# A change to a kernel

A Trainium2 kernel in Tile. Each change is traced through the code before it is run; then its result is given, and at the end why.

## The inputs

From the reference program:

~~~python
D_MODEL = 1024
BATCH = 1
SEQ = 512
DEPTH = 1
GRID_W = 64
HEAD_DIM = 64
NA_HEADS = 8
NA_KH_MAX = 8
NA_KW = 16
NA_QBLK = 16
NA_BAND = 2 * NA_KW
NA_W = NA_HEADS * HEAD_DIM
GQA_HEADS = 8
GQA_KV_HEADS = 2
GQA_QBLK = 128
ROPE_THETA = 10000.0
GQA_Q_W = GQA_HEADS * HEAD_DIM
GQA_KV_W = GQA_KV_HEADS * HEAD_DIM
MEM_TOKENS = 256
MEM_HEADS = 4
MEM_HEAD_DIM = 128
MEM_W = MEM_HEADS * MEM_HEAD_DIM
N_BRANCH = 3
BRANCH_WIDTH = 512
GATE_W = N_BRANCH * D_MODEL
IN_W = 3 * NA_W + GQA_Q_W + 2 * GQA_KV_W + MEM_W + GATE_W
N_EXPERTS = 16
EC_CAPACITY_FACTOR = 2
D_FF_EXPERT = 1024
LN_EPS = 1e-5
RMS_EPS = 1e-6
DN_ALPHA = (2 * DEPTH) ** 0.25
DN_BETA = (8 * DEPTH) ** -0.25
NEG_INF = -1e30
kernel_name = "hybrid_natten_gqa_mem_ec_moe_deepnorm"
_drawn_inputs = setup_inputs
def setup_inputs(seed: int = 0) -> dict:
    key = jax.random.key(seed)
    ks = jax.random.split(key, 20)
    def nrm(k, shape, scale):
        return jax.random.normal(k, shape, jnp.float32) * scale
    return {
        "x": nrm(ks[0], (BATCH, SEQ, D_MODEL), 1.0),
        "mem": nrm(ks[1], (BATCH, MEM_TOKENS, D_MODEL), 1.0),
        "w_in": nrm(ks[2], (DEPTH, D_MODEL, IN_W), D_MODEL ** -0.5),
        "b_gate": nrm(ks[3], (DEPTH, GATE_W), 0.1),
        "na_rpb": nrm(ks[4], (DEPTH, NA_HEADS, 2 * NA_KH_MAX - 1, 2 * NA_KW - 1), 0.05),
        "gqa_q_gain": 1.0 + nrm(ks[5], (DEPTH, HEAD_DIM), 0.1),
        "gqa_k_gain": 1.0 + nrm(ks[6], (DEPTH, HEAD_DIM), 0.1),
        "w_mem_kv": nrm(ks[7], (DEPTH, D_MODEL, 2 * MEM_W), D_MODEL ** -0.5),
        "w_branch": nrm(ks[8], (DEPTH, N_BRANCH, BRANCH_WIDTH, D_MODEL), BRANCH_WIDTH ** -0.5),
        "w_out": nrm(ks[9], (DEPTH, D_MODEL, D_MODEL), D_MODEL ** -0.5 * DN_BETA),
        "ln1_g": 1.0 + nrm(ks[10], (DEPTH, D_MODEL), 0.1),
        "ln1_b": nrm(ks[11], (DEPTH, D_MODEL), 0.02),
        "w_router": nrm(ks[12], (DEPTH, D_MODEL, N_EXPERTS), D_MODEL ** -0.5),
        "w_gate_up": nrm(ks[13], (DEPTH, N_EXPERTS, D_MODEL, 2 * D_FF_EXPERT), D_MODEL ** -0.5),
        "w_down": nrm(ks[14], (DEPTH, N_EXPERTS, D_FF_EXPERT, D_MODEL), D_FF_EXPERT ** -0.5 * DN_BETA),
        "ln2_g": 1.0 + nrm(ks[15], (DEPTH, D_MODEL), 0.1),
        "ln2_b": nrm(ks[16], (DEPTH, D_MODEL), 0.02),
    }
def setup_inputs(seed=0):
    import zlib
    import numpy as np
    out = dict(_drawn_inputs(seed))
    spreads = {}
    factors = {'b_gate': 8.0,
     'na_rpb': 26.693,
     'gqa_q_gain': 8.0,
     'gqa_k_gain': 8.0,
     'ln1_b': 2.799,
     'ln2_b': 2.869}
    for name, (base, spread) in spreads.items():
        noise = np.random.default_rng([zlib.crc32(name.encode()), seed]).standard_normal(out[name].shape)
        drawn = base * np.exp(spread * noise) if base else spread * noise
        out[name] = __import__('jax').numpy.asarray(drawn.astype(out[name].dtype))
    for name, factor in factors.items():
        out[name] = (out[name] * factor).astype(out[name].dtype)
    return out
~~~

## The kernel

This version passes the check below. Parts that the changes do not touch are left out, as marked.

~~~python
import math
from contextlib import ExitStack
import concourse.bass as bass
import concourse.tile as tile
from concourse import mybir
from concourse.masks import make_identity
from concourse._compat import with_exitstack
F32 = mybir.dt.float32
F32R = mybir.dt.float32r
F16 = mybir.dt.float16
I32 = mybir.dt.int32
AF = mybir.ActivationFunctionType
ALU = mybir.AluOpType
AX = mybir.AxisListType
PSUM = bass.MemoryType.PSUM
P = 128
D = 1024
S = 512
KD = 8
NT = 4
NEXP = 16
CAP = 64
DN_ALPHA = 2.0 ** 0.25
LN_EPS = 1e-5
RMS_EPS = 1e-6
NEG = -1e30
RSQRT_SEED = float(0x5F3759DF)
RSQRT_SEED_NEG = float(0x5F3759DF - (1 << 30) - (1 << 22))
N_UNITS = 74
RING = ("E0", "A2", "A3", "A0", "A1", "B0", "B1", "A8", "P", "PT", "A4", "raw", "G0a", "G0b", "G1a", "N", "X", "lo", "A7", "G1b", "Ma",
        "Mb", "VS", "bf")
ONCE = ("G1a", "G1b", "lo")
LEAVE = {"VS": 9, "bf": 9, "Mb": 11}
# ... lines 34 to 40 stand in the diff
def layer_kernel(ctx: ExitStack, tc: tile.TileContext, xt, xn, first0, wu, bgate, rpb, gains, wrt,
                 lnp, lnt, wgu, wdn, csn, nmask, tri, iota, out, dbg=None):
    nc = tc.nc
    dbg = dbg or {}
    def dump(name, ap):
        if name in dbg:
            nc.sync.dma_start(dbg[name], ap)
    cp = ctx.enter_context(tc.tile_pool(name="cp", bufs=1))
    rp = ctx.enter_context(tc.tile_pool(name="rp", bufs=1))
    sp = ctx.enter_context(tc.tile_pool(name="sp", bufs=4))
    ps = ctx.enter_context(tc.tile_pool(name="ps", bufs=1, space=PSUM))
    ctx.enter_context(tc.manual_schedule())
    def R(tag, shape, name, dt=F32, bufs=None):
        return rp.tile(shape, dt, name=name, tag=tag, bufs=bufs)
    PS_BUFS = {"mm": 3, "S0": 1, "S1": 1, "T0": 1, "T1": 1, "Y": 1}
    class Halves:
        def __init__(self, a, b):
            self.t = (a, b)
        def __getitem__(self, ix):
            k = ix[1]
            if isinstance(k, slice):
                h = k.start // 4
                k = slice(k.start - 4 * h, k.stop - 4 * h)
            else:
                h, k = divmod(k, 4)
            return self.t[h][(ix[0], k) + tuple(ix[2:])]
    def RH(tag, name, dt=F32R):
        return Halves(*(R(tag + c, [P, 4, S], name + c, dt) for c in "ab"))
    turn = {"S": 0, "T": 0}
    def PB(tag, name, shape=(P, 512), ix=None):
        if tag in turn:
            if ix is None:
                ix = turn[tag]
                turn[tag] = 1 - ix
            tag += str(ix)
        return ps.tile(list(shape), F32, name=name, tag=tag, bufs=PS_BUFS[tag])
    def small(shape, name, dt=F32, bufs=2):
        return sp.tile(shape, dt, name=name, tag=name, bufs=bufs)
    def hi_lo(hi, lo, src):
        nc.scalar.copy(hi, src)
        nc.vector.tensor_tensor(lo, src, hi.bitcast(F32), op=ALU.subtract)
    def rsqrt(y, v, hv, a):
        rsqrt_seed(y, v, hv)
        rsqrt_steps(y, hv, a)
    def rsqrt_seed(y, v, hv):
        nc.vector.tensor_scalar(y.bitcast(I32), v.bitcast(I32), -0.5, RSQRT_SEED, op0=ALU.mult, op1=ALU.add)
        nc.vector.tensor_scalar(hv, v, -0.5, None, op0=ALU.mult)
    def rsqrt_steps(y, hv, a):
        for _ in range(3):
            nc.vector.tensor_tensor(a, y, y, op=ALU.mult)
            nc.vector.tensor_tensor(a, a, hv, op=ALU.mult)
            nc.vector.scalar_tensor_tensor(y, a, 1.5, y, op0=ALU.add, op1=ALU.mult)
    def rsqrt_col(var, scale):
        v, hv, y, a = (small([P, 1], n) for n in ("rq_v", "rq_h", "rq_y", "rq_a"))
        nc.gpsimd.tensor_scalar(v, var, scale, LN_EPS, op0=ALU.mult, op1=ALU.add)
        nc.gpsimd.tensor_scalar(hv, v, -0.5, None, op0=ALU.mult)
        nc.gpsimd.tensor_scalar(y.bitcast(I32), v.bitcast(I32), -0.5, RSQRT_SEED, op0=ALU.mult, op1=ALU.add)
        for _ in range(3):
            nc.gpsimd.tensor_scalar(a, y, hv, y, op0=ALU.mult, op1=ALU.mult)
            nc.gpsimd.tensor_scalar(y, a, 1.5, y, op0=ALU.add, op1=ALU.mult)
        return y
    twins = {}
    def twin(tag, dt=F32):
        if tag not in twins:
            twins[tag] = [R(tag, [P, 2, 1024], f"{tag}_twin", dt), 0]
        t = twins[tag]
        t[1] += 1
        return t[0][:, (t[1] - 1) % 2]
    def hi_tile(i):
        return R(("hi", "hiB", "hi3")[i % 3], [P, 1024], f"whi{i}", F32R)
    class Stream:
        AHEAD_DMA = 2
        def __init__(self):
            self.nd = 0
            self.ns = 0
            self.used = 0
            self.raw = {}
            self.hl = {}
        def _dma(self):
            i = self.nd
            if 2 <= i < 10:
                if i % 2 == 0:
                    self.wide = R(("A7", "A8", "B0", "B1")[i // 2 - 1], [P, 2, 1024], f"raw{i}")
                t = self.wide[:, i % 2]
            else:
                t = twin("raw")
# ... lines 127 to 131 left out
        def _split(self):
# ... lines 133 to 136 left out
            if i in HOMES:
                both = R(HOMES[i], [P, 2, 1024], f"whl{i}", F32R)
# ... lines 139 to 145 left out
        def prefetch(self, n=2):
            while self.ns < min(N_UNITS, self.used + n):
                self._split()
            while self.nd < min(N_UNITS, self.ns + self.AHEAD_DMA):
# ... lines 150 to 156 left out
    def lo_tile(i):
        if i % 3 == 2:
            return R("lo2", [P, 1024], f"wlo{i}", F32R)
        return twin("lo", F32R)
    after = {}
    ws = Stream()
    fr = [R(t, [P, 2, 768], f"first{j}") for j, t in enumerate(("A2", "Ma"))]
    fh = [R(t, [P, 2, 768], f"firsth{j}", F32R) for j, t in enumerate(("A3", "E0"))]
# ... lines 165 to 195 left out
    warm = PB("Y", "warm")
# ... lines 197 to 246 left out
    ST = {}
    def g_mem():
        ST["A5"] = R("A5", [P, 2, 1024], "mkzs")
        ST["A6"] = R("A6", [P, 2, 1024], "mvzs")
        mk = R("bf", [P, 2, 4, 256], "mkT", F32R)
        mv = ST["A6"][:, 0].rearrange("p (m f) -> p m f", m=2)
        qm = [R(t, [P, 4, S], f"qmT{t}", F32R) for t in ("A2", "Ma")]
        ST.update(mkT=mk, mv=mv, qmT=qm)
# ... lines 255 to 356 left out
    def g_gqa():
        kk = R("A7", [P, 4, S], "kk", F32R)
        b1t = R("B1", [P, 2, 1024], "vgt")
        vg = b1t[:, 0, :512].rearrange("p (m f) -> p m f", m=NT)
        ST.update(khh=kk[:, 0:2], klo=kk[:, 2:4], vg=vg, qs=(R("A4", [P, 4, S], "qs0", F32R), R("A8", [P, 4, S], "qs1", F32R)),
                  rope=(R("VS", [P, 1024], "ropesq"), b1t[:, 1]), zr=R("B0", [P, 2, 1024], "ropeout"))
        for q in range(3):
            us = ws.take(2)
            zs = ST["A5" if q % 2 else "A6"][:, 1, :512 if q == 0 else 1024].rearrange("p (m c) -> p m c", m=NT)
# ... lines 366 to 432 left out
                    nc.gpsimd.tensor_tensor(macc[:, j], macc[:, j], tmp, op=ALU.add)
            if pre:
                yield from pre(jp)
    def g_na_qk(hp):
        if hp == 0:
            ST["nqk"] = R("A0", [P, 4, S], "nqk", F32R)
            ST["nklo"] = R("A1", [P, 2, S], "nklo", F32R)
        st, klo = ST["nqk"], ST["nklo"]
        for i in range(2):
            u, = ws.take()
            ws.prefetch()
            acc = PB("mm", f"nqk{hp}{i}")
            t_unit(acc, u, xh, xl)
            yield
            for h in range(2):
                hb = 64 * h
                lb = 64 - hb
                src = acc[hb:hb + 64]
                if i == 0:
                    q = st[:, h]
                    nc.scalar.activation(q[hb:hb + 64], src, AF.Copy, scale=0.125)
                    nc.vector.scalar_tensor_tensor(q[lb:lb + 64], src, 0.125, q[hb:hb + 64].bitcast(F32),
                                                   op0=ALU.mult, op1=ALU.subtract)
                else:
                    k = st[:, 2 + h]
                    nc.scalar.copy(k[hb:hb + 64], src)
                    nc.scalar.copy(k[lb:lb + 64], src)
                    for o in (hb, lb):
                        nc.vector.tensor_tensor(klo[o:o + 64, h], src, k[o:o + 64].bitcast(F32), op=ALU.subtract)
    def g_na_gates():
        sg = [R("A4", [P, 4, S], "sg0"), R("A7", [P, 4, S], "sg1")]
        ST["sg"] = sg
        for j in range(8):
            ev = gate_piece(0, j, sg[j // 4][:, j % 4])
            yield
            ev()
    def recip_norm(pt, sm, heads):
        rc = small([P, 2], "rc")
        nc.vector.reciprocal(rc, sm)
        for h in range(2):
            nc.vector.tensor_scalar(heads(h), heads(h), rc[:, h:h + 1], None, op0=ALU.mult)
    class MemUnit:
        GROUP = 1
        def __init__(self, hp, m):
            self.hp, self.m = hp, m
        def S(self):
            self.s = PB("S", f"ms{self.hp}{self.m}", (P, 2, 256))
            for h in range(2):
                hh = 2 * self.hp + h
                qh, ql = (t[:, hh, self.m * P:(self.m + 1) * P] for t in ST["qmT"])
                kh, kl = (ST["mkT"][:, i, hh] for i in range(2))
                nc.tensor.matmul(self.s[:, h], qh, kh, start=True, stop=False)
                nc.tensor.matmul(self.s[:, h], qh, kl, start=False, stop=False)
                nc.tensor.matmul(self.s[:, h], ql, kh, start=False, stop=True)
        def soft(self):
            self.p = twin("P")[:, :512].rearrange("p (h c) -> p h c", h=2)
            nm = small([P, 2], "nm")
            self.sm = small([P, 2], "sm")
            nc.vector.tensor_reduce(nm, self.s, axis=AX.X, op=ALU.max, negate=True)
            for h in range(2):
                nc.scalar.activation(self.p[:, h], self.s[:, h], AF.Exp, bias=nm[:, h:h + 1],
                                     accum_out=self.sm[:, h:h + 1])
        def norm(self):
            recip_norm(self.p, self.sm, lambda h: self.p[:, h])
        def T(self):
            self.t = PB("T", f"mt{self.hp}{self.m}", (P, 4, P))
            for i in range(4):
                nc.tensor.transpose(self.t[:, i], self.p[:, i // 2, (i % 2) * P:(i % 2 + 1) * P], ident)
        def tev(self):
            self.pt = twin("PT")[:, :512].rearrange("p (k c) -> p k c", k=4)
            nc.vector.tensor_copy(self.pt, self.t)
        def PV(self, _):
            self.y = PB("Y", f"my{self.hp}{self.m}", (P, 2, P))
            for h in range(2):
                hh = 2 * self.hp + h
                for kc in range(2):
                    nc.tensor.matmul(self.y[:, h], ST["mv"][:, kc, hh * P:(hh + 1) * P], self.pt[:, 2 * h + kc],
                                     start=(kc == 0), stop=(kc == 1))
        def yev(self, _):
            yh, yl = ST["y2"]
# ... lines 513 to 519 stand in the diff
            self.s = []
            for h in range(2):
                g = self.hp // 2
                tok = slice(self.m * P, (self.m + 1) * P)
                q = ST["qs"][g][:, 2 * (self.hp % 2) + h, tok]
                s = PB("S", f"gs{self.hp}{self.m}{h}")
                nc.tensor.matmul(s, q, ST["khh"][:, g], start=True, stop=False)
                nc.tensor.matmul(s, q, ST["klo"][:, g], start=False, stop=True)
                self.s.append(s)
        def soft(self):
            self.p = twin("P").rearrange("p (h c) -> p h c", h=2)
            self.sm = small([P, 2], "sm")
            nm = small([P, 2], "nm")
            for h in range(2):
                nc.vector.tensor_reduce(nm[:, h:h + 1], self.s[h], axis=AX.X, op=ALU.max, negate=True)
                nc.scalar.activation(self.p[:, h], self.s[h], AF.Exp, bias=nm[:, h:h + 1],
                                     accum_out=self.sm[:, h:h + 1])
        def norm(self):
            recip_norm(self.p, self.sm, lambda h: self.p[:, h])
        def T(self):
            self.t = []
            for h in range(2):
                t = PB("T", f"gt{self.hp}{self.m}{h}", (P, 4, P))
                for kc in range(4):
# ... lines 544 to 550 stand in the diff
            self.y = PB("Y", f"gy{self.hp}{self.m}")
            kvh = self.hp // 2
            for j, u in enumerate(group):
                for kc in range(4):
                    for h in range(2):
                        nc.tensor.matmul(self.y[h * 64:h * 64 + 64, j * P:(j + 1) * P],
                                         ST["vg"][:, kc, kvh * 64:kvh * 64 + 64], u.pt[:, h, kc],
                                         start=(kc == 0), stop=(kc == 3))
        def yev(self, group):
            yh, yl = ST["y1"]
            n = len(group) * P
            d = (slice(None), self.hp, slice(self.m * P, self.m * P + n))
            hi_lo(yh[d], yl[d], self.y[:, :n])
    def na_bias(hp):
        bf = R("bf", [P, 2, 8, 48], f"bf{hp}")
        for bq in range(2):
            for c in range(8):
                p0 = bq * 64 + c
                nc.sync.dma_start(bf[p0:p0 + 57:8], bass.AP(
                    tensor=rpb.tensor, offset=rpb.offset + 2 * hp * 8 * 63 + 15 - 8 * bq - c,
                    ap=[[64 * 63, 8], [63, 16], [1, 48]]))
        bm = R("A8" if hp % 2 == 0 else "B1", [P, 2, 3, 256], f"bm{hp}")
        for ty in range(3):
            for h in range(2):
                nc.gpsimd.tensor_tensor(
                    bm[:, h, ty].rearrange("p (b r c) -> p r b c", b=4, r=8),
                    bf[:, h, :, 16 - 8 * ty:48 - 8 * ty].rearrange("p r (b c) -> p r b c", b=4),
                    mask_t[:, ty, None, :].to_broadcast([P, 8, 32]).rearrange("p r (b c) -> p r b c", b=4),
                    op=ALU.add)
        ST[f"bm{hp}"] = bm
    class NaUnit:
        BLK = (0, 1, 3, 4)
        GROUP = 2
        def __init__(self, hp, cp2):
            self.hp, self.cp2 = hp, cp2
            self.id = f"{hp}{cp2}"
        def S(self):
            self.s = [PB("S", f"ns{self.id}{h}", (P, 2, 256)) for h in range(2)]
            for i in range(2):
                cb = 2 * self.cp2 + i
                k0 = self.BLK[cb] * 64
                q = [ST["nqk"][:, h, cb * P:(cb + 1) * P] for h in range(2)]
                for h in range(2):
                    nc.tensor.matmul(self.s[h][:, i], q[h], ST["nqk"][:, 2 + h, k0:k0 + 256], start=True, stop=False)
                for h in range(2):
                    nc.tensor.matmul(self.s[h][:, i], q[h], ST["nklo"][:, h, k0:k0 + 256], start=False, stop=True)
        def soft(self):
            self.p = twin("P").rearrange("p (h i c) -> p h i c", h=2, i=2)
            nm = small([P, 2, 2], "nm4")
            self.sm = small([P, 2, 2], "sm4")
            bm = ST[f"bm{self.hp}"]
            for h in range(2):
                nc.vector.tensor_tensor(self.p[:, h], self.s[h], bm[:, h, self.cp2:self.cp2 + 2], op=ALU.add)
                nc.vector.tensor_reduce(nm[:, h], self.p[:, h], axis=AX.X, op=ALU.max, negate=True)
                for i in range(2):
                    nc.scalar.activation(self.p[:, h, i], self.p[:, h, i], AF.Exp, bias=nm[:, h, i:i + 1],
                                         accum_out=self.sm[:, h, i:i + 1])
        def norm(self):
            rc = small([P, 2, 2], "rc4")
            nc.vector.reciprocal(rc, self.sm)
            for h in range(2):
                for i in range(2):
                    nc.vector.tensor_scalar(self.p[:, h, i], self.p[:, h, i], rc[:, h, i:i + 1], None, op0=ALU.mult)
        def T(self):
            self.t = [PB("T", f"nt{self.id}{h}", (P, 4, P)) for h in range(2)]
            for h in range(2):
                for i in range(2):
                    for kc in range(2):
                        nc.tensor.transpose(self.t[h][:, 2 * i + kc], self.p[:, h, i, kc * P:(kc + 1) * P], ident)
        def tev(self):
            self.pt = twin("PT").rearrange("p (h k c) -> p h k c", h=2, k=4)
            nc.vector.tensor_copy(self.pt[:, 0], self.t[0])
            nc.scalar.copy(self.pt[:, 1], self.t[1])
        def PV(self, group):
            self.y = PB("Y", f"ny{self.id}", (P, 4, P))
            for u in group:
                u.products(self.y[:, 2 * (u.cp2 - self.cp2):])
        def products(self, y):
            for i in range(2):
                cb = 2 * self.cp2 + i
                for kc in range(2):
# ... lines 632 to 635 left out
                    for h in range(2):
                        hh = 2 * self.hp + h
                        nc.tensor.matmul(y[h * 64:h * 64 + 64, i], vt[:, hh * 64:hh * 64 + 64],
                                         self.pt[:, h, 2 * i + kc], start=(kc == 0), stop=(kc == 1))
# ... lines 640 to 644 left out
    class Attn:
# ... lines 646 to 651 left out
        def step(self):
# ... lines 653 to 656 left out
            if b and len(b) < b[0].GROUP and (u or a):
# ... lines 658 to 660 left out
            if b and b[0].GROUP > 1:
                b[0].PV(b)
            if a:
                a.T()
            if b and b[0].GROUP == 1:
                b[0].PV(b)
            if u:
                u.soft()
            if a:
                a.tev()
            if u:
                u.norm()
            if b:
                b[0].yev(b)
                self.ready = []
            if a:
                self.ready = self.ready + [a]
            self.last = u
            return True
        def drain(self):
            while self.step():
                pass
    at = Attn()
    def run(gen, every=0.0, delay=0):
        acc = -every * delay
        for _ in gen:
            acc += every
            while acc >= 1.0:
                acc -= 1.0
                at.step()
            if bg:
                bg.pop(0)()
    class Ring:
        def __init__(self):
            self.order = []
            for e in range(NEXP):
                lead = {NEXP - 2: 3, NEXP - 1: 1}.get(e, 4)
                self.order += [("gu", e, k) for k in range(lead)]
                if e:
                    self.order += [("dn", e - 1, k) for k in range(4)]
                self.order += [("gu", e, k) for k in range(lead, KD)]
            self.order += [("dn", NEXP - 1, k) for k in range(4)]
            self.free = list(RING)
            self.n = 0
            self.t = {}
            self.tag = {}
            self.leave = {t: self.order.index(("gu", e, 0)) for t, e in LEAVE.items()}
        def load(self):
            i = self.n
            kind, e, k = key = self.order[i]
            tag = self.tag[key] = self.free.pop(0)
            if kind == "gu":
                src = wgu[e, k * P:(k + 1) * P, :].rearrange("p (j n) -> p j n", j=2)
            else:
                src = wdn[e, k].rearrange("p (j n) -> p j n", j=2)
            if tag in PAIRED:
                t = [R(g, [P, D], f"{kind}{e}_{k}_{j}") for j, g in enumerate(PAIRED[tag])]
            else:
                full = R(tag, [P, 2, D], f"{kind}{e}_{k}")
                t = [full[:, j] for j in range(2)]
            if tag in PAIRED or i == len(self.order) - 1:
                for j in range(2):
                    nc.sync.dma_start(t[j], src[:, j])
            else:
                nc.sync.dma_start(full, src)
            self.t[key] = t
            self.n += 1
        def upto(self, n):
            while self.free and self.n < min(n, len(self.order)):
                self.load()
        def more(self, limit):
            self.upto(min(limit, self.n + 1))
        def get(self, *key):
            return self.t.pop(key)
        def done(self, *key):
            tag = self.tag.pop(key)
            if tag not in ONCE and not (tag in LEAVE and self.order.index(key) >= self.leave[tag]):
                self.free.append(tag)
            self.upto(len(self.order))
    ring = Ring()
    for i in range(7):
        after[N_UNITS - 14 + i] = [lambda: ring.more(7)]
    run(g_mem())
    ST["y2"] = (R("A0", [P, 4, S], "ymh", F32R), R("A1", [P, 4, S], "yml", F32R))
    at.add([MemUnit(hp, m) for hp in range(2) for m in range(NT)])
    run(g_gqa(), 0.85)
# ... lines 747 to 752 stand in the diff
    at.drain()
    na_bias(0)
    run(g_na_qk(0))
    at.add([NaUnit(0, i) for i in range(2)])
    dump("vg", ST["vg"]); dump("v_na", ST["v_na"])
    dump("ygh", ST["y1"][0].bitcast(F32))
    ST["y0"] = (R("A5", [P, 4, S], "ynh", F32R), R("A6", [P, 4, S], "ynl", F32R))
    def between(jp):
        while at.units:
            at.step()
        if jp < 3:
            na_bias(jp + 1)
            yield from g_na_qk(jp + 1)
            at.add([NaUnit(jp + 1, i) for i in range(2)])
    run(g_branch(1, False, between), 0.5)
    rt = R("bf", [P, 32, 64], "rt")
    aff, pos = (cp.tile([P, NT, NEXP], F32, name=n) for n in ("aff", "pos"))
    wr_t = rt[:, 12:14].rearrange("p a (k e) -> p (a k) e", e=NEXP)
    nc.sync.dma_start(wr_t, wrt)
    lnr = rt[:32, 14:16].rearrange("p a b -> p (a b)")
    nc.sync.dma_start(lnr, lnp.rearrange("a (j n) -> (a j) n", n=P))
    top = rt[:48, 16]
    msk = rt[:, 18].bitcast(F16).rearrange("p (m a e) -> p m a e", m=NT, a=2)
    ones_h = rt[:, 19].bitcast(F16)
    id32 = cp.tile([64, 32], F32R, name="id32")
    lnhl = cp.tile([64, P], F32R, name="lnhl")
    def ln_split():
        for i in (0, 32):
            nc.scalar.copy(id32[i:i + 32], ident[i:i + 32, i:i + 32])
        hi_lo(lnhl[0:32], lnhl[32:64], lnr)
    cnt = rt[:, 2:4].rearrange("p a (m e) -> p m a e", m=NT)
    st_all = rt[:, 5:7].rearrange("p a b -> p (a b)")[:, :96].rearrange("p (m q s) -> p m q s", m=NT, q=4)
    ones_f = rt[:, 7:9].rearrange("p a b -> p (a b)")
    nc.gpsimd.memset(ones_f, 1.0)
    lgA = rt[:, 9].rearrange("p (m e) -> p m e", m=NT)
    rb = rt[:, 10][:, :NEXP]
    wsum = rt[:, 10][:, NEXP:3 * NEXP].rearrange("p (a e) -> p a e", a=2)
    nc.gpsimd.memset(ones_h, 1.0)
    wg_t = rt[:, 2:4].rearrange("p a (k e) -> p (a k) e", e=NEXP)
    wb_t = rt[:, 0:2].rearrange("p a (k e) -> p (a k) e", e=NEXP)
    wg_g = rt[:, 27:31].rearrange("p a b -> p (a b)").rearrange("p (k e) -> p k e", e=32)
    nc.gpsimd.memset(wg_g, 0.0)
    fold = rt[:, 31, :NEXP]
    wps = []
    def router_scale():
        nc.vector.tensor_reduce(fold, ident.rearrange("p (j e) -> p e j", e=32)[:, :NEXP], axis=AX.X, op=ALU.add)
        for i, w in enumerate((wg_t, wb_t)):
            nc.vector.tensor_tensor(w, wr_t, lnT[:, i, :, None].to_broadcast([P, KD, NEXP]), op=ALU.mult)
            nc.vector.tensor_reduce(wsum[:, i], w.rearrange("p k e -> p e k"), axis=AX.X, op=ALU.add)
    def router_sums():
        wps.append(PB("mm", "wps")[:, :2 * NEXP])
        nc.tensor.matmul(wps[0], ones_f, wsum.rearrange("p a e -> p (a e)"), start=True, stop=True)
    def router_centre():
        nc.vector.tensor_copy(rb, wps[0][:, NEXP:])
        nc.vector.scalar_tensor_tensor(wg_g[:, :, :NEXP], wps[0][:, None, :NEXP].to_broadcast([P, KD, NEXP]), -1.0 / D, wg_t,
                                       op0=ALU.mult, op1=ALU.add)
    bg.extend([lambda: None, router_scale, lambda: None, router_sums, router_centre, ln_split])
    run(g_na_gates(), 1.0)
    at.drain()
    dump("ynh", ST["y0"][0].bitcast(F32))
    dump("macc", ST["macc"])
    mhl = [R(t, [P, 2, KD, P], f"mhl{m}", F32R) for m, t in enumerate(("G0a", "G0b", "G1a", "G1b"))]
    macc = ST["macc"]
    def g_na_proj():
        for jp in range(4):
            u, = ws.take()
            ws.prefetch()
            for jj in range(2):
                j = 2 * jp + jj
                acc = proj_piece(u, jj, *ST["y0"], f"pr0{j}")
                yield
                tmp = R("tmp", [P, S], f"tm0{j}", bufs=2)
                nc.vector.scalar_tensor_tensor(tmp, ST["sg"][j // 4][:, j % 4], 1.0, acc, op0=ALU.add, op1=ALU.mult)
                nc.vector.tensor_tensor(tmp, tmp, macc[:, j], op=ALU.add)
                for m in range(NT):
                    nc.scalar.copy(mhl[m][:, 0, j], tmp[:, m * P:(m + 1) * P])
                    nc.gpsimd.tensor_tensor(mhl[m][:, 1, j], tmp[:, m * P:(m + 1) * P], mhl[m][:, 0, j].bitcast(F32),
                                            op=ALU.subtract)
    tri_t = R("VS", [P, NT, S], "tri_t", F16)
    nc.scalar.dma_start(tri_t, tri)
    X1 = []
    def load_x1(h):
        X1.append(R("M" + "ab"[h], [P, 2, D], f"x1{h}"))
        nc.sync.dma_start(X1[h], xn[:, 2 * h:2 * h + 2])
    def x1(m):
        return X1[m // 2][:, m % 2]
    for i, f in enumerate((lambda: load_x1(0), lambda: load_x1(1), lambda: ring.more(8), lambda: ring.more(9),
                           lambda: ring.more(10))):
        after[N_UNITS - 5 + i] = [f]
    run(g_na_proj())
    a01, a23 = (rt[:48, i:j].rearrange("p a b -> p (a b)") for i, j in ((22, 24), (24, 27)))
    nc.gpsimd.memset(a01, 0.0)
    nc.gpsimd.memset(a23, 0.0)
    XT, LG = {}, {}
    mvs = rt[:, 20, :2 * NT].rearrange("p (m a) -> p m a", m=NT)
    rs_h, rs_y, rs_a, nmx, sme, rce = (rt[:, 20, 8 * i:8 * i + NT] for i in range(1, 7))
    def r_transpose(m, k0, n=4):
        t = R("tmp", [P, n, P], f"x1T{m}{k0}", bufs=2)
        tp = PB("T", f"x1t{m}{k0}", (P, n, P))
        for j in range(n):
            k = k0 + j
            nc.tensor.transpose(tp[:, j], x1(m)[:, k * P:(k + 1) * P], ident)
            XT[m, k] = t[:, j]
        nc.scalar.copy(t, tp)
    lgt = R("t", [P, NT, P], "lgT")
    lgT = {(m, 0): lgt[:, m] for m in range(NT)}
    lgT.update({(m, 4): rt[:, r:r + 2].rearrange("p a b -> p (a b)") for m, r in enumerate((0, 2, 12))})
    def r_groups(m, k0):
        gp = PB("mm", f"lgt{m}{k0}")[:, :P]
        for j in range(4):
            nc.tensor.matmul(gp[32 * j:32 * j + 32], wg_g[:, k0 + j], XT.pop((m, k0 + j)), start=True, stop=True)
        nc.scalar.copy(lgT[m, k0], gp)
    def r_fold(m):
        LG[m] = PB("mm", f"lg{m}")
        for k0 in (0, 4):
            nc.tensor.matmul(LG[m][:, :NEXP], lgT[m, k0], fold, start=(k0 == 0), stop=(k0 == 4))
    def r_rest(m, k0, n):
        if k0 == 4:
            LG[m] = PB("mm", f"lg{m}")
            nc.tensor.matmul(LG[m][:, :NEXP], lgT[m, 0], fold, start=True, stop=False)
        for k in range(k0, k0 + n):
            nc.tensor.matmul(LG[m][:, :NEXP], XT.pop((m, k)), wg_g[:, k, :NEXP], start=False, stop=(k == 7))
    def wo_evac(m, acc, c0, n, q):
        x = x1(m)[:, c0:c0 + n]
        nc.vector.scalar_tensor_tensor(x, x, 2.0 * DN_ALPHA, acc[:, :n], op0=ALU.mult, op1=ALU.add)
        nc.vector.bn_stats(st_all[:, m, q], x)
    def row_scale(ms, nq):
        c = slice(ms[0], ms[-1] + 1)
        for m in ms:
            nc.vector.bn_aggr(mvs[:, m], st_all[:, m, :nq])
        yield
        hv, y, a = rs_h[:, c], rs_y[:, c], rs_a[:, c]
        nc.vector.tensor_scalar(hv, mvs[:, c, 1], 4.0 * LN_EPS, -0.5, op0=ALU.add, op1=ALU.mult)
        yield
        nc.vector.tensor_scalar(y.bitcast(I32), hv.bitcast(I32), -0.5, RSQRT_SEED_NEG, op0=ALU.mult, op1=ALU.add)
        yield
        for i in range(3):
            if len(ms) == 1:
                nc.vector.tensor_scalar(a, y, hv, y, op0=ALU.mult, op1=ALU.mult)
                yield
                nc.vector.tensor_scalar(y, a, 1.5, y, op0=ALU.add, op1=ALU.mult)
            else:
                nc.vector.tensor_tensor(a, y, y, op=ALU.mult)
                nc.vector.tensor_tensor(a, a, hv, op=ALU.mult)
                yield
                nc.vector.scalar_tensor_tensor(y, a, 1.5, y, op0=ALU.add, op1=ALU.mult)
            yield
    def affinity(ms):
        ex = {m: LG[m][:, NEXP:2 * NEXP] for m in ms}
        for m in ms:
            nc.vector.scalar_tensor_tensor(lgA[:, m], LG.pop(m)[:, :NEXP], rs_y[:, m:m + 1], rb, op0=ALU.mult,
                                           op1=ALU.add)
        c = slice(ms[0], ms[-1] + 1)
        nc.vector.tensor_reduce(nmx[:, c], lgA[:, c], axis=AX.X, op=ALU.max, negate=True)
        for m in ms:
            nc.scalar.activation(ex[m], lgA[:, m], AF.Exp, bias=nmx[:, m:m + 1], accum_out=sme[:, m:m + 1])
        yield
        nc.vector.reciprocal(rce[:, c], sme[:, c])
        for m in ms:
            nc.vector.scalar_tensor_tensor(aff[:, m], ex[m], rce[:, m:m + 1], ones_f[:, :NEXP], op0=ALU.mult, op1=ALU.mult)
        yield
    def r_back(m):
# ... lines 915 to 921 stand in the diff
    def norm_cols(ms):
        c = slice(ms[0], ms[-1] + 1)
        nc.gpsimd.tensor_scalar(r13[:, c], rs_y[:, c], X_SCALE, None, op0=ALU.mult)
        for m in ms:
            nc.gpsimd.tensor_scalar(nb_t[:, m:m + 1], mvs[:, m, 0:1], r13[:, m:m + 1], -1.0, op0=ALU.mult, op1=ALU.mult)
    def x1_norm(m):
        nc.scalar.activation(x1(m), x1(m), AF.Identity, bias=nb_t[:, m:m + 1], scale=r13[:, m:m + 1])
        nc.scalar.copy(XH[:, m], x1(m))
        for h in range(2):
            c = slice(h * 512, h * 512 + 512)
            nc.gpsimd.tensor_tensor(XL[:, m, c], x1(m)[:, c], XH[:, m, c], op=ALU.subtract)
    XH, XL = (R(t, [P, NT, D], f"x{t}", F16) for t in ("A5", "A6"))
    def wo_part(acc, m, u, kp, c, n, hooks={}):
        h, lo = (x.rearrange("p (k c) -> p k c", k=2) for x in u)
        for k in range(2):
            kk = 2 * kp + k
            hooks.get(kk, lambda: None)()
            nc.tensor.matmul(acc, mhl[m][:, 0, kk], h[:, k, c:c + n], start=(kk == 0), stop=False)
            nc.tensor.matmul(acc, mhl[m][:, 0, kk], lo[:, k, c:c + n], start=False, stop=False)
            nc.tensor.matmul(acc, mhl[m][:, 1, kk], h[:, k, c:c + n], start=False, stop=(kk == KD - 1))
    accs = [PB(("mm", "mm", "mm", "Y")[m], f"wo{m}") for m in range(NT)]
    for kp in range(4):
        u, = ws.take()
        ws.prefetch(2)
        for m in range(NT):
            wo_part(accs[m], m, u, kp, 0, 512)
            if kp == 3:
                wo_evac(m, accs[m], 0, 512, 0)
                if m == 3:
                    r_groups(0, 0)
                    r_groups(1, 0)
                if m:
                    r_transpose(m - 1, 0)
    us = ws.take(2)
    ws.prefetch(2)
    us += ws.take(2)
    ring.upto(N_EARLY + 3)
    def w_rest(m, c, n, q, hooks={}):
        acc = PB("S", f"woc{m}{c}")
        for kp in range(4):
            wo_part(acc[:, :n], m, us[kp], kp, c, n, hooks)
        wo_evac(m, acc, 512 + c, n, q)
    def rounds(src, lead, dst, back):
        for r in range(8):
            win = src[:, lead - 8 * (r + 1) if lead else 0:]
            b = 56 - 8 * r if back else 8 * r
            t = fresh[:, b:b + 8] if back and r == 0 else dst[:, b:b + 8]
            old = fresh[:, 56:] if lead and r == 0 else win
            nc.vector.max(out=t, in_=old)
            yield
            if r < 7:
                nc.vector.match_replace(out=win, in_to_replace=t, in_values=old, imm_value=-1.0)
                yield
    def steps(*gens):
        for g in gens:
            next(g, None)
    def all_of(g):
        for _ in g:
            pass
    def keep_warm(n, bank="T"):
        warm2 = PB(bank, "warm2")
        for _ in range(n):
            nc.tensor.matmul(warm2[:, :P], ident, ident, start=True, stop=True)
    w_rest(0, 0, 512, 1, {2: lambda: r_transpose(3, 0), 5: then(lambda: r_groups(2, 0), lambda: r_groups(3, 0))})
    w_rest(1, 0, 512, 1, {2: lambda: r_transpose(0, 4)})
    all_of(row_scale((0, 1), 2))
    norm_cols((0, 1))
    w_rest(2, 0, 512, 1, {1: lambda: r_transpose(1, 4), 3: then(lambda: r_groups(0, 4), lambda: r_groups(1, 4)),
                          4: then(lambda: r_fold(0), lambda: r_fold(1), lambda: all_of(affinity((0, 1))))})
    fresh = None
    s2 = row_scale((2,), 2)
    seg = rounds(a01, 0, a23[:, 0:64], True)
    def sort_first():
        nonlocal fresh
        fresh = PB("Y", "fresh")[:48, :192]
        nc.scalar.copy(fresh, a23)
        for _ in range(8):
            steps(s2, seg)
        steps(seg, seg)
    w_rest(3, 0, 384, 1, {1: then(lambda: r_back(0), lambda: r_back(1), sort_first), 2: lambda: r_transpose(2, 4),
# ... lines 1002 to 1080 left out
    def gather(pr):
# ... lines 1082 to 1087 left out
        for f in range(KD):
            g = PB({3: "S", 4: "T"}.get(f, "mm"), f"ga{pr}{f}", ix=int(pr == 0))[:, :P]
# ... lines 1090 to 1102 left out
        gp = PB("Y", f"gw{pr}")[:, :6]
# ... lines 1104 to 1111 left out
    def gate_up(e, ks):
        pr, i = divmod(e, 2)
        if ks[0] == 0:
            GU[e] = tuple(PB(t, f"{n}{e}", ix=0 if e == NEXP - 1 and t == "S" else e % 2) for t, n in (("S", "g"), ("T", "u")))
# ... lines 1116 to 1157 left out
    def down(e):
        y = PB("Y", f"y{e}")
# ... lines 1160 to 1209 left out
    def combine(pr, other):
        yh, yl = YP.pop(pr)
        g = GT.pop(pr)
        for i in range(2 * NT):
            m, o = divmod(i, 2)
            c = slice(o * 512, (o + 1) * 512)
            cb = PB({3: "S", 4: "T"}.get(i, "mm"), f"cb{pr}{m}{o}", ix=other)
# ... lines 1217 to 1221 left out
    def last_tables():
        row, tab = (R(t, [P, 2, D], n) for t, n in zip(("VS", "bf"), ("ln2row", "last")))
        ST.update(g2=row[:, 0], b2=row[:, 1], gB=tab[:, 0, :512], bB=tab[:, 0, 512:], junk=tab[:, 1, :512],
                  pair=tab[:, 1, 512:640], diff=tab[:, 1, 640:768],
                  pick=tab[:, 1, 768:].rearrange("p (m s) -> p m s", m=NT))
# ... lines 1227 to 1245 left out
        ST.update(half=half, base=base)
# ... lines 1247 to 1257 left out
        at = PB("mm", "rowat")
# ... lines 1259 to 1263 left out
    class Rows:
# ... lines 1265 to 1287 left out
        def down(self):
            ys = PB("Y", f"y{E - 1}a"), PB("T", f"y{E - 1}b", ix=0)
# ... lines 1290 to 1292 left out
        def combine(self, m):
            for o, (_, c) in enumerate(HALVES):
                cb = PB("T" if (m, o) == (1, 1) else "mm", f"cbe{m}{o}", ix=0)
# ... lines 1296 to 1316 left out
    def last_rows(h, hT):
# ... lines 1318 to 1321 left out
        t, d = PB("T", "lastst", ix=0)[:, :2], PB("Y", "lastd")[:, :1]
# ... lines 1323 to 1432 left out
def _prep(inp):
# ... lines 1434 to 1467 left out
    assert len(units) == N_UNITS
# ... lines 1469 to 1488 left out
    memt = np.asarray(inp["mem"])[0].T.reshape(8, 128, 256).swapaxes(0, 1)
    return {
        "xt": xp.T.reshape(8, 128, 512).swapaxes(0, 1),
# ... lines 1492 to 1494 left out
        "bgate": np.asarray(inp["b_gate"])[0].reshape(24, 128).T,
# ... lines 1496 to 1499 left out
        "lnt": np.stack([np.asarray(inp[n])[0].reshape(8, 128).T for n in ("ln1_g", "ln1_b")], 1),
# ... lines 1501 to 1523 left out
~~~

## The check

Each version is built for the chip and then run in the instruction-level simulator with its race detector on. The run must end, and the outputs must be finite and agree with the reference within bounds. A version can fail by a data race, a semaphore race, a deadlock, NaN or inf, wrong values, a read of memory that it has not written, or a refusal by the build. The simulator fills memory that was never written with NaN and refuses most reads of bytes that still belong to an earlier tile. Tile gives a tile its slot at its first write; tiles of one tag take their slots in the order in which the code first writes them, while other ready work may be reordered; a deadlock over slots is found when the kernel is built. The race detector takes semaphore waits and drains, with what follows from them, as order. Queue order serves between TensorE's matmuls and transposes, except in the row-tile case below; on another engine it does not order a compute instruction's write after an earlier compute instruction's read, whatever the distance. It also counts as data races, when nothing orders them, two engines on one PSUM bank and 32-partition quadrant, reads included; two matmuls from different row tiles of one tiling mode into one bank and quadrant; and two Pool instructions in which different Q7 cores both read or both write the same 16 partitions, the cores being counted from each operand's start partition. A wait on an engine's compute instruction covers its earlier compute instructions. Most reads of SBUF or PSUM bytes last written under another tensor's name are refused, padding included.

## Change 1, to the kernel above

~~~diff
--- before.py
+++ after.py
@@ -34,7 +34,7 @@
 LAST_ROWS = "Mb"
 PAIRED = {"X": ("lo2", "hi3"), "N": ("hiB", "hm")}
 N_EARLY = 12
-HOMES = {30: "E0", 31: "A5", 32: "A6", 33: "bf", N_UNITS - 1: "A7"}
+HOMES = {30: "E0", 31: "A5", 32: "A6", N_UNITS - 1: "A7"}
 X_SCALE = 1024.0
 A_SCALE = 16384.0
 @with_exitstack
@@ -513,7 +513,7 @@
             d = (slice(None), slice(2 * self.hp, 2 * self.hp + 2), slice(self.m * P, (self.m + 1) * P))
             hi_lo(yh[d], yl[d], self.y)
     class GqaUnit:
-        GROUP = 2
+        GROUP = 4
         def __init__(self, hp, m):
             self.hp, self.m = hp, m
         def S(self):
@@ -544,7 +544,8 @@
                     nc.tensor.transpose(t[:, kc], self.p[:, h, kc * P:(kc + 1) * P], ident)
                 self.t.append(t)
         def tev(self):
-            self.pt = twin("PT").rearrange("p (h k c) -> p h k c", h=2, k=4)
+            pt = ST["pt"][self.m - 2] if self.m > 1 else twin("PT")
+            self.pt = pt.rearrange("p (h k c) -> p h k c", h=2, k=4)
             nc.vector.tensor_copy(self.pt[:, 0], self.t[0])
             nc.scalar.copy(self.pt[:, 1], self.t[1])
         def PV(self, group):
@@ -747,6 +748,8 @@
     at.drain()
     dump("ymh", ST["y2"][0].bitcast(F32))
     ST["y1"] = (R("A2", [P, 4, S], "ygh", F32R), R("A3", [P, 4, S], "ygl", F32R))
+    more_pt = R("bf", [P, 2, 1024], "more_pt")
+    ST["pt"] = [more_pt[:, i] for i in range(2)]
     at.add([GqaUnit(hp, m) for hp in range(4) for m in range(NT)])
     run(g_branch(2, True), 1.0, 4)
     run(g_na_v(), 1.0)
@@ -915,7 +918,7 @@
         if m == 3:
             nc.tensor.transpose(fresh[:NEXP, 64:], aff[:, m], ident)
             return
-        ap = PB("T" if m == 2 else "Y", f"ap{m}")
+        ap = PB("T" if m else "Y", f"ap{m}")
         nc.tensor.transpose(ap[:NEXP, :P], aff[:, m], ident)
         nc.scalar.copy(fresh[32:32 + NEXP, 64:] if m == 2 else a01[32 * m:32 * m + NEXP], ap[:NEXP, :P])
     nb_t, r13 = rt[:, 21, :NT], rt[:, 21, 8:8 + NT]
~~~

### Trace

1. Hunks in order.
 - `HOMES` loses `33: "bf"`: unit 33 falls back to `hi_tile`/`lo_tile`.
 - `GqaUnit.GROUP` goes from 2 to 4: `PV`, `yev`, one Y bank, `Attn.step`.
 - `tev` uses `ST["pt"][self.m - 2]` for m = 2, 3 and `twin("PT")` for m = 0, 1.
 - `more_pt` is a new tile on tag `bf`, [P, 2, 1024] F32, viewed as two halves.
 - `r_back(1)` moves its PSUM tile from Y to T, which toggles `turn["T"]` once more.

2. Which phase uses unit 33? The widths give 8 + 4 units for memory, so 0–11; three `ws.take(2)` in `g_gqa`, 12–17; 8 gates and 4 projections in `g_branch(2, True)`, 18–29; four of V in `g_na_v`, 30–33. Then `g_na_qk(0)` has 34 and 35. The totals 46 + 8 + 12 + 8 = 74 match `N_UNITS`. The body of `g_na_v` is left out.

3. Can unit 33 collide in the hi tags? 33 % 3 = 0 selects `hi`, last held by unit 27 of `g_branch(2)`; 28 had `hiB` and 29 `hi3`. Units 34, 35, 36 go to `hiB`, `hi3`, `hi`. With all four V units taken, `used` is 34, and the default `prefetch(2)` splits 34 and 35 only. Unit 36 is split when `used` reaches 35, after the first take in `g_na_qk(0)`, which stands after `run(g_na_v(), 1.0)`. So unit 33's reads are already emitted when `hi` is claimed again.

4. The lo side: 33 % 3 = 0 takes `twin("lo", F32R)`. The order of twin users becomes 27, 28, 33, 34, 36, 37, so 33 replaces 27's half, 34 replaces 28's, and 36 replaces 33's. Each half returns three units later, which is the distance the `hi` tags allow too. The twin is one tile whose overlaps Tile tracks. Shape [P, 1024] and F32R equal the halves of the former home.

5. Is `bf` free for `more_pt`? Its former holder is `mkT`, read in `MemUnit.S`; `at.drain()` stands directly before the new lines, so those reads are emitted. The slot is taken at the first write, `tev` of hp 0, m = 2. The next holder in the printed code is `bf0` from `na_bias(0)`, after another `at.drain()`, when hp 3's `PV` has been emitted. With unit 33 moved away, nothing printed takes `bf` between. Size is 2 × 1024 × 4 = 8192 bytes, equal to `mkT` (2·4·256·4), so the tag does not grow.

6. Are the pt bytes written before use? Unit m = 2 gets half 0, m = 3 half 1. `tev` writes `self.pt[:, 0]` (512 values) on VectorE and `self.pt[:, 1]` on ScalarE, filling the half. `PV` reads `u.pt[:, h, kc]`, under the same name. The dtype is F32, as in the PT twin.

7. Grouping by hand: units are ordered (0,0) … (3,3). `ready` reaches four with (0,0)–(0,3) while `a` is (1,0). In that step `b[0].PV(b)` precedes `a.T()` and `a.tev()`, so PT half 0 is overwritten only after the matmuls that read it; Tile orders the engines. (1,2) writes `more_pt` two steps later. A middle group is (2,0)–(2,3); the last is (3,0)–(3,3), reached in the drain or in the run before it, with `u` and `a` empty. Sixteen divides by four, so no group mixes hp. Lines 653–656 and 658–660 are left out; the printed condition and `self.ready + [a]` do not assume two.

8. Does Y hold four units? j = 3 ends at column 512, exactly 2 KiB, one bank. Each j finishes kc 0..3 before j + 1 starts. The Trainium skill's PSUM page says a starting matmul clears written-bits, not data, over the bank in its quadrants; completed columns keep their sums. h = 0 and h = 1 occupy different quadrants, so their interleaving is harmless. K is 128 for each, so no row tiles differ. `yev` uses b[0].m = 0, n = 512: destination 0:512 matches.

9. `r_back`: m = 0 uses Y, m = 1 now T, then `sort_first` claims Y for `fresh` after ap0's copy. Can the T shift trap a live tile? Each printed alternating T user, `r_transpose` and `r_back`, emits its copy before the next claim; `keep_warm` has no reader; `gate_up` and `gather` fix `ix`. Parity can therefore change which bank waits, not the order of claims and reads. Lines 1002–1080 are left out. Transpose into [:16, :128] and the copy to a01[32:48] are unchanged.

10. Weighing: no fault was found. The riskiest new access is `more_pt` in `bf`, overwritten by `na_bias(0)`; the `at.drain()` ahead of it closes that. Unit 33 in `hi` rests partly on the unseen `g_na_v`. The forecast is a pass.

Verdict before the run: it passes the check (chance of passing: 87 in 100).

### Result

The version passed the check. It also gave the right result on a Trainium2 chip.

## Why change 1 passed

A near version deadlocked:

~~~text
DeadlockException: Deadlock detected!
Tile whl33_2009 (needed by I-2010, InstTensorCopy from kernel.py::80) is waiting for a slot of tag 'bf' of pool 'rp' (bufs=1); all of that tag's slots are held by more_pt_1166.
If the tiles on a line above must be live at the same time, raise bufs= for their tag or give some of them another tag.
  line 1522, in kernel: with tile.TileContext(nc) as tc:
~~~

From that version to this one:

~~~diff
--- before.py
+++ after.py
@@ -35,5 +35,5 @@
 PAIRED = {"X": ("lo2", "hi3"), "N": ("hiB", "hm")}
 N_EARLY = 12
-HOMES = {30: "E0", 31: "A5", 32: "A6", 33: "bf", N_UNITS - 1: "A7"}
+HOMES = {30: "E0", 31: "A5", 32: "A6", N_UNITS - 1: "A7"}
 X_SCALE = 1024.0
 A_SCALE = 16384.0
~~~

The place most likely to break is tag `bf`, which has one slot. `more_pt` is first written at `tev` of `(0, 2)` and serves m = 2 and 3 for all four hp, so its last read is `PV` of hp 3. Whatever claims `bf` before that read is emitted must wait for work that stands later.

The changed `HOMES` keeps unit 33 out of that span: `HOMES = {30: "E0", 31: "A5", 32: "A6", N_UNITS - 1: "A7"}`. Its pieces now come from `hi_tile` and `lo_tile`. The next printed claimant of `bf` is `bf0` in `na_bias(0)`, after `at.drain()`.

In the near version `33: "bf"` made `R(HOMES[i], ...)` ask for the slot as `whl33`. The message names that pair: `whl33_2009`, needed by `I-2010`, waits while `more_pt_1166` holds all slots. `I-2010` is likely the copy that splits unit 33. That split is emitted while GQA units are still pending, so the release of `more_pt` lies behind it.

The deciding rule comes from the message, the check's text and the kernel's `tc.manual_schedule()`: a tile needs a slot at its first write, with bufs=1 a second must wait for the first's accessors, and where each engine keeps the written order, accessors that stand behind that write on its engine are never reached. The build found this deadlock, so the near version never reached a chip.

The trace in hindsight. The forecast was right. Step 5 decided it: "With unit 33 moved away, nothing printed takes `bf` between." It did not show that unit 33's split falls inside the life of `more_pt`; the near run shows that.

Step 4, "Each half returns three units later", is false at the change: 27 to 33 and 28 to 34 are six units; 33 to 36 and 34 to 37 are three.

Step 9, "Each printed alternating T user, `r_transpose` and `r_back`", is false: `GqaUnit.T` and `NaUnit.T` also alternate, claiming two T tiles before `tev` copies either. They finish before `r_back`, so the finding stands.

Step 7's "reached in the drain" rests on the left-out `g_na_v`; steps 3 and 9 also lean on left-out lines. The pass settles the doubts of steps 3 and 9 for this version.

To carry over. When a long-lived buffer is put on a tag with one slot, list every claimant of that tag, table entries such as `HOMES` included, and check that none is first written between the buffer's first write and its last read.
